# A change to a kernel

A Trainium2 kernel in Tile for eight cores. Each change is traced through the code before it is run; then its result is given, and at the end why.

## The inputs

From the reference program:

~~~python
D_MODEL = 2048
BATCH = 1
SEQ = 256
DEPTH = 1
CHUNK = 64
GLA_HEADS = 4
GLA_DK = D_MODEL // 2 // GLA_HEADS
GLA_DV = D_MODEL // GLA_HEADS
GLA_RANK = 16
GLA_TAU = 16.0
GMLP_BLOCK = 128
GMLP_GROUPS = 4
GMLP_DG = D_MODEL // GMLP_GROUPS
D_FF = ((8 * D_MODEL + 3 * 256 - 1) // (3 * 256)) * 256
PLE_DIM = 256
ALPHA = (2 * DEPTH) ** 0.25
BETA = (8 * DEPTH) ** -0.25
LN_EPS = 1e-5
SPLIT_SIZES = (
    GLA_HEADS * GLA_DK,
    GLA_HEADS * GLA_DK,
    GLA_HEADS * GLA_DV,
    GLA_HEADS * GLA_DV,
    GLA_HEADS * GLA_RANK,
    D_MODEL,
    D_MODEL,
    D_MODEL,
    D_MODEL,
)
D_IN = sum(SPLIT_SIZES)
kernel_name = "hybrid_gla_gmlp_deepnorm_block"
_first_inputs = setup_float32
_narrow_inputs = setup_float32
~~~

The reference program's inputs, by name, type and shape, before any split over the cores:

~~~text
x: bfloat16 [1, 256, 2048]
p: bfloat16 [1, 1, 256, 256]
ln0_g: bfloat16 [2048]
ln0_b: bfloat16 [2048]
w_in: bfloat16 [1, 2048, 14400]
b_in: bfloat16 [1, 14400]
w_f2: bfloat16 [1, 4, 16, 256]
b_f2: bfloat16 [1, 4, 256]
gla_norm_g: bfloat16 [1, 4, 512]
gmlp_ln_g: bfloat16 [1, 4, 512]
gmlp_ln_b: bfloat16 [1, 4, 512]
w_s: bfloat16 [1, 4, 128, 128]
b_s: bfloat16 [1, 4, 128]
w_o: bfloat16 [1, 2048, 2048]
ln1_g: bfloat16 [1, 2048]
ln1_b: bfloat16 [1, 2048]
w_gu: bfloat16 [1, 2048, 11264]
w_down: bfloat16 [1, 5632, 2048]
w_pg: bfloat16 [1, 2048, 2048]
b_pg: bfloat16 [1, 2048]
w_pu: bfloat16 [1, 256, 2048]
ln2_g: bfloat16 [1, 2048]
ln2_b: bfloat16 [1, 2048]
~~~

## The kernel

This version passes the check below.

~~~python
import numpy as np
from concourse import mybir
import concourse.bass as bass
from concourse import replica_groups as rg
ALL = [list(range(8))]
BF = mybir.dt.bfloat16
F32 = mybir.dt.float32
I32 = mybir.dt.int32
AF = mybir.ActivationFunctionType
OP = mybir.AluOpType
PE_Q, SP_Q, DVE_Q, POOL_Q = (mybir.EngineType.PE, mybir.EngineType.SP, mybir.EngineType.DVE,
                            mybir.EngineType.Pool)
ALPHA = 2.0 ** 0.25
EPS = 1e-5
C8 = ("core_a", "core_b", "hbm")
C4 = ("core_a", "core_b")
def input_shard_spec():
    return {
        "w_f2": (None, C4, None, "hbm"),
        "b_f2": (None, C4, "hbm"),
        "gla_norm_g": (None, C4, "hbm"),
        "gmlp_ln_g": (None, C4, "hbm"),
        "gmlp_ln_b": (None, C4, "hbm"),
        "w_s": (None, C4, None, None),
        "b_s": (None, C4, None),
        "w_o": (None, C8, None),
        "w_down": (None, C8, None),
        "w_pg": (None, None, C8),
        "b_pg": (None, C8),
        "w_pu": (None, None, C8),
    }
def _bf16(a):
    import ml_dtypes
    return np.asarray(a, dtype=ml_dtypes.bfloat16)
def kernel(tc, ins, outs):
    nc = tc.nc
    out = outs[0]
    V, A, G, T = nc.vector, nc.scalar, nc.gpsimd, nc.tensor
    eye = np.eye(128, dtype=np.float32)
    ii = np.arange(128)
    sel8 = (ii[:, None] // 8 == ii[None, :] // 8).astype(np.float32) / 2048.0
    eye_d = nc.inline_tensor(_bf16(eye), name="eye")
    sel_d = nc.inline_tensor(sel8.astype(np.float32), name="sel")
    dmas = []
    window = [1100 * 1024]
    hold = []
    def sync_after(i, j):
        tc.add_manual_dep(i.ins, j.ins.name,
                          mybir.DependencyInfo(mybir.DependencyClass.Sync, mybir.DependencyReason.DATA), reason="pace")
    def order_after(i, j):
        tc.add_manual_dep(i.ins, j.ins.name,
                          mybir.DependencyInfo(mybir.DependencyClass.NoSync, mybir.DependencyReason.SCHED_ONLY),
                          reason="order")
    smalls = []
    def wdma(out_ap, in_ap, small=1):
        i = nc.sync.dma_start(out=out_ap, in_=in_ap)
        if hold:
            j = hold.pop()
            if j is not None:
                sync_after(i, j)
        size = 2 * int(np.prod(out_ap.shape))
        for j, n in reversed(dmas):
            size += n
            if size > window[0]:
                sync_after(i, j)
                break
        dmas.append((i, 2 * int(np.prod(out_ap.shape))))
        for _ in range(min(small, len(smalls))):
            nc.sync.dma_start(out=smalls[0][0], in_=smalls[0][1])
            smalls.pop(0)
        return i
    def sdma(out_ap, in_ap):
        smalls.append((out_ap, in_ap))
    import contextlib
    with contextlib.ExitStack() as es:
        P = es.enter_context(tc.sbuf_pool(name="main", bufs=1))
        acc = es.enter_context(tc.psum_pool(name="acc", bufs=4))
        aux = es.enter_context(tc.psum_pool(name="aux", bufs=4))
        es.enter_context(tc.manual_schedule(engines={PE_Q, SP_Q, DVE_Q, POOL_Q}))
        def accT(shape, dt=F32, nm="acc"):
            return acc.tile(shape, dt, name=nm, tag="acc")
        def auxT(shape, dt=F32, nm="aux"):
            return aux.tile(shape, dt, name=nm, tag="aux")
        def sb(shape, dt, nm, tag=None):
            return P.tile(shape, dt, name=nm, tag=tag or nm)
        epsr = sb([128, 1], F32, "epsr")
        V.memset(epsr[:], EPS)
        pre = sb([128, 1], F32, "pre")
        A.activation(pre[:], epsr[:], AF.Sqrt)
        mhalf = sb([128, 2], F32, "mhalf")
        V.memset(mhalf[:], -0.5)
        ones = sb([128, 128], BF, "ones")
        V.memset(ones[:], 1.0)
        I_t = sb([128, 128], BF, "eye_s")
        SEL_t = sb([128, 128], F32, "sel_s")
        I_bf, SEL = I_t[:], SEL_t[:]
        GB = [sb([128, 2, 256], BF, "GB%d" % i) for i in range(3)]
        def gb_src(src):
            return src.rearrange("(n f) -> n f", f=256).unsqueeze(0).broadcast_to([16, 8, 256])
        xs = sb([128, 2, 256], BF, "xs")
        w_in = ins["w_in"][0]
        b_in = ins["b_in"]
        wv = sb([128, 16, 272], BF, "wv", "Swv")
        wpu = sb([128, 2, 256], BF, "wpu")
        pin = sb([128, 2, 256], BF, "pin")
        x_own = ins["x"][0].rearrange("(b q) d -> q b d", b=2)
        for arm in tc.SwitchCoreId([SP_Q], n=128):
            r = arm.logical % 8
            nc.sync.dma_start(out=xs[:], in_=x_own[r * 16:r * 16 + 16].rearrange("t b (n f) -> (t n) b f", f=256))
            nc.sync.dma_start(out=SEL_t[:], in_=sel_d[:, :])
            for q in range(2):
                if q == 1:
                    nc.sync.dma_start(out=GB[0][:, 0, :], in_=gb_src(ins["ln0_g"]))
                    nc.sync.dma_start(out=GB[0][:, 1, :], in_=gb_src(ins["ln0_b"]))
                    nc.sync.dma_start(out=I_t[:], in_=eye_d[:, :])
                    nc.sync.dma_start(out=pin[:], in_=ins["p"][0, 0].rearrange("(b p) n -> p b n", p=128))
                    nc.sync.dma_start(out=wpu[:], in_=ins["w_pu"][0].rearrange("(k p) n -> p k n", p=128))
                    nc.sync.dma_start(out=wv[:, :, 256:272], in_=w_in[:, (r // 2) * 16 + 6144:(r // 2) * 16 + 6160]
                                      .rearrange("(k p) n -> p k n", p=128))
                k0, k1 = (0, 8) if q == 0 else (8, 12)
                nc.sync.dma_start(out=wv[:, k0:k1, 0:256],
                                  in_=w_in[k0 * 128:k1 * 128, r * 256 + 2048:r * 256 + 2304]
                                  .rearrange("(k p) n -> p k n", p=128))
        pid = nc.sync.partition_id()
        MSK_t = sb([128, 128], BF, "msk_s")
        MSK = MSK_t[:]
        EYE_t = sb([128, 128], F32, "eyef_s")
        EYEF = EYE_t[:]
        G.memset(MSK, 1.0)
        G.memset(MSK_t[0:64, 64:128], 0.0)
        def wload(t, c0, base, ncol, step, n_dma=4, small=1):
            kk = 16 // n_dma
            for q in range(n_dma):
                wdma(t[:, q * kk:(q + 1) * kk, c0:c0 + ncol],
                     w_in[q * kk * 128:(q + 1) * kk * 128, bass.ds(pid * step + base, ncol)]
                     .rearrange("(k p) n -> p k n", p=128), small)
        def wcols(nm, base, ncol, step, n_dma=4):
            t = sb([128, 16, ncol], BF, nm, "S" + nm)
            wload(t, 0, base, ncol, step, n_dma)
            return t
        brow = sb([128, 528], BF, "brow")
        V.memset(brow[:], 0.0)
        bs = sb([128, 128], BF, "bs")
        V.memset(bs[:], 0.0)
        vA = sb([3, 128], BF, "vA")
        vB = sb([12, 128], BF, "vB")
        wf2 = sb([16, 128], BF, "wf2")
        ws = sb([128, 128], BF, "ws")
        sdma(brow[0:1, 0:256], b_in[:, bass.ds(pid * 256 + 2048, 256)])
        sdma(brow[0:1, 256:272], b_in[:, bass.ds((pid // 2) * 16 + 6144, 16)])
        for o_, i_ in smalls:
            nc.sync.dma_start(out=o_, in_=i_)
        smalls.clear()
        def rsqrt(v, n, nm):
            y = sb([128, n], F32, nm + "_y")
            G.tensor_tensor(y[:], v, mhalf[:, 0:n], op=OP.pow)
            return y
        def pair(dst, src, nm):
            with tc.collective(replica_groups=ALL, shared_outs=[dst], sems=1, alternate_barrier_sems=True,
                               stream=nm) as cc:
                (r,) = cc.sems
                for arm in tc.SwitchCoreId([mybir.EngineType.Pool], n=128):
                    pi = rg.get_cc_xor_peer_info(arm.logical, 1)
                    cc.remote_dma(dst, src, remote_sem=r, pid=pi.peer_pid, routing_id=pi.peer_routing_id,
                                  dma_engine_mask=pi.peer_dma_mask)
                    cc.wait_inc(r, bin(pi.peer_dma_mask).count("1"), acquire=[dst])
        def bcast(dst, src, stream=None, **kw):
            with tc.collective(replica_groups=ALL, shared_outs=[dst], sems=1, stream=stream) as cc:
                (r,) = cc.sems
                inc = cc.remote_dma_broadcast_einops(dst, src, remote_sem=r, **kw)
                cc.wait_inc(r, inc, acquire=[dst])
        def to_rank0(dst, src, stream):
            with tc.collective(replica_groups=ALL, shared_outs=[dst[:]], sems=1, stream=stream) as cc:
                (s,) = cc.sems
                for arm in tc.SwitchCoreId([mybir.EngineType.Pool], n=128):
                    r = arm.logical % 8
                    if r:
                        pi = rg.get_cc_xor_peer_info(arm.logical, r)
                        cc.remote_dma(dst[:, r, :], src[:], remote_sem=s, pid=pi.peer_pid,
                                      routing_id=pi.peer_routing_id, dma_engine_mask=pi.peer_dma_mask)
                    else:
                        n = sum(bin(rg.get_cc_xor_peer_info(arm.logical + q, q).peer_dma_mask).count("1")
                                for q in range(1, 8))
                        cc.wait_entry_barrier(synchronizes=[dst[:]])
                        cc.wait_inc(s, n, acquire=[dst[:]])
        onesf = sb([128, 256], F32, "onesf")
        V.memset(onesf[:], 1.0)
        seg = [0, 128, 256, 512]
        KT = sb([128, 768], BF, "KT")
        V.memset(KT[:], 0.0)
        fT = [sb([128, 6, 128], BF, "fT%d" % b) for b in range(2)]
        for b in range(2):
            V.memset(fT[b][64:128, 5, :], 0.0)
        warm_ps = auxT([128, 128], F32, "warm")
        def warm(n):
            for _ in range(n):
                T.matmul(warm_ps[:], lhsT=ones[:], rhs=ones[:], start=True, stop=True)
        hO = [sb([128, 256], BF, "hO%d" % b) for b in range(2)]
        hT = [sb([128, 8, 256], BF, "hT%d" % b) for b in range(2)]
        def to_feat(dst, y, between=None):
            pT = auxT([128, 2, 128], BF, "pT")
            for g2 in range(2):
                T.transpose(pT[:, g2, :], y[:, g2 * 128:(g2 + 1) * 128], I_bf)
            if between:
                between()
            return V.tensor_copy(dst.rearrange("p (t n g) -> p g t n", g=2, n=8),
                                 pT[:].rearrange("p g (t n) -> p g t n", n=8))
        pu = sb([128, 2, 256], BF, "pu")
        pTs = sb([128, 2, 256], BF, "pTs")
        def ple_t():
            pT_ = auxT([128, 2, 256], BF, "ppT")
            for kb in range(2):
                for b in range(2):
                    T.transpose(pT_[:, kb, b * 128:(b + 1) * 128], pin[:, b, kb * 128:(kb + 1) * 128], I_bf)
            order_after(A.activation(pre[:], epsr[:], AF.Softplus), A.copy(pTs[:], pT_[:]))
        def ple_up():
            pup = auxT([128, 2, 256], F32, "pup")
            for cb in range(2):
                for kb in range(2):
                    T.matmul(pup[:, cb, :], lhsT=wpu[:, kb, cb * 128:(cb + 1) * 128], rhs=pTs[:, kb, :],
                             start=kb == 0, stop=kb == 1)
            V.tensor_scalar(pu[:], pup[:], 0.5 / ALPHA, None, op0=OP.mult)
        warm(22)
        y0 = [None, None]
        ln0 = []
        for b in range(2):
            s1 = sb([128, 16], F32, "ln0s1%d" % b)
            s2 = sb([128, 16], F32, "ln0s2%d" % b)
            rr = V.reduce_sum(s1[:, 0:1], xs[:, b, :], axis=mybir.AxisListType.X)
            junk = sb([128, 256], BF, "j0%d" % b)
            A.activation(junk[:], xs[:, b, :], AF.Square, accum_out=s2[:, 0:1])
            ln0.append((s1, s2, rr))
        p20 = []
        for b in range(2):
            s1, s2, rr = ln0[b]
            p20.append(auxT([128, 2], F32, "p20"))
            T.matmul(p20[b][:, 0:1], lhsT=SEL, rhs=s1[:, 0:1], start=True, stop=True)
            T.matmul(p20[b][:, 1:2], lhsT=SEL, rhs=s2[:, 0:1], start=True, stop=True)
        warm(8)
        st0 = []
        for b in range(2):
            st0.append((sb([128, 2], F32, "me0%d" % b), sb([128, 1], F32, "nv0%d" % b),
                        sb([128, 1], F32, "sd0%d" % b), sb([128, 256], F32, "t0%d" % b),
                        sb([128, 256], BF, "y0%d" % b)))
        def ln0_stat(b):
            me0, nv0, sd0, t0, y = st0[b]
            V.tensor_copy(me0[:], p20[b][:])
            V.tensor_scalar(nv0[:], me0[:, 0:1], me0[:, 0:1], me0[:, 1:2], op0=OP.mult, op1=OP.subtract)
            return A.activation(sd0[:], nv0[:], AF.Sqrt, scale=-1.0, bias=epsr[:])
        def ln0_y(b):
            me0, nv0, sd0, t0, y = st0[b]
            V.scalar_tensor_tensor(t0[:], xs[:, b, :], me0[:, 0:1], GB[0][:, 0, :], op0=OP.subtract, op1=OP.mult)
            V.reciprocal(sd0[:], sd0[:])
            V.scalar_tensor_tensor(y[:], t0[:], sd0[:, 0:1], GB[0][:, 1, :], op0=OP.mult, op1=OP.add)
        ln0_stat(0)
        ln0_y(0)
        sq_last = ln0_stat(1)
        for b in range(2):
            if b:
                ln0_y(1)
            cp = to_feat(hO[b][:], st0[b][4])
            hold.insert(0, cp)
            bcast(hT[b][:], hO[b][:], stream="g%d" % b, repeat="R p f -> S p R f")
            if b == 0:
                ple_t()
                warm(12)
        ple_up()
        warm(4)
        V.tensor_copy(EYEF, I_bf)
        SEL8 = sb([128, 128], F32, "sel8")
        V.tensor_scalar(SEL8[:], SEL, 256.0, None, op0=OP.mult)
        gzln = sb([128, 2, 256], BF, "gzln")
        pid_a = nc.scalar.partition_id()
        def adma(out_ap, in_ap, after):
            order_after(nc.scalar.dma_start(out=out_ap, in_=in_ap), after)
        kq_base = lambda p: (p % 2) * 1024 + (p // 2) * 256
        adma(vA[0:2, :], b_in[0, bass.ds(kq_base(pid_a), 256)].rearrange("(k p) -> k p", p=128), sq_last)
        adma(vA[2:3, :], ins["b_f2"][0], sq_last)
        adma(wf2[:], ins["w_f2"][0, 0], sq_last)
        sdma(brow[0:1, 272:528], b_in[:, bass.ds(pid * 256 + 8256, 256)])
        wkq = sb([128, 16, 256], BF, "wkq")
        wdma(wv[:, 12:16, 0:256], w_in[1536:2048, bass.ds(pid * 256 + 2048, 256)].rearrange("(k p) n -> p k n", p=128),
             small=0)
        for k0, k1 in ((0, 4), (4, 8), (8, 12), (12, 16)):
            wdma(wkq[:, k0:k1, :], w_in[k0 * 128:k1 * 128, bass.ds(kq_base(pid), 256)].rearrange("(k p) n -> p k n", p=128))
        for i, base in enumerate((4096, 6208, 10304, 12352)):
            sdma(vB[2 * i:2 * i + 2, :], b_in[0, bass.ds(pid * 256 + base, 256)].rearrange("(k p) -> k p", p=128))
        wz = wcols("wz", 8256, 256, 256)
        sdma(vB[8:10, :], ins["gla_norm_g"][0, 0].rearrange("(k p) -> k p", p=128))
        sdma(vB[10:12, :], ins["b_pg"][0].rearrange("(k p) -> k p", p=128))
        sdma(ws[:], ins["w_s"][0, 0])
        sdma(bs[0:1, :], ins["b_s"][0])
        sdma(gzln[:, 0, :], ins["gmlp_ln_g"][0].broadcast_to([128, 256]))
        sdma(gzln[:, 1, :], ins["gmlp_ln_b"][0].broadcast_to([128, 256]))
        wog = wcols("wog", 4096, 256, 256)
        wu = wcols("wu", 6208, 256, 256)
        wga = wcols("wga", 10304, 256, 256)
        wgb = wcols("wgb", 12352, 256, 256)
        window[0] = 900 * 1024
        wo = sb([128, 2, 2048], BF, "wo")
        for cb in range(2):
            for q in range(2):
                wdma(wo[:, cb, q * 1024:(q + 1) * 1024],
                     ins["w_o"][0, cb * 128:(cb + 1) * 128, q * 1024:(q + 1) * 1024])
        for i, n in ((1, "ln1"), (2, "ln2")):
            sdma(GB[i][:, 0, :], gb_src(ins[n + "_g"][0]))
            sdma(GB[i][:, 1, :], gb_src(ins[n + "_b"][0]))
        w_gu = ins["w_gu"][0]
        wgu = sb([128, 16, 1408], BF, "wgu")
        for c0, src, ncol, nd in ((0, 0, 256, 4), (768, 5632, 256, 4), (256, 256, 448, 8), (1024, 5632 + 256, 384, 8),
                                  (704, 5632 + 640, 64, 2)):
            kk = 16 // nd
            for q in range(nd):
                wdma(wgu[:, q * kk:(q + 1) * kk, c0:c0 + ncol],
                     w_gu[q * kk * 128:(q + 1) * kk * 128, bass.ds(pid * 704 + src, ncol)]
                     .rearrange("(k p) n -> p k n", p=128))
        wpg = sb([128, 16, 256], BF, "wpg", "Swz")
        for q in range(4):
            wdma(wpg[:, q * 4:(q + 1) * 4, :],
                 ins["w_pg"][0, q * 512:(q + 1) * 512, :].rearrange("(k p) n -> p k n", p=128))
        wd = [sb([128, 2, 2048], BF, "wd%d" % i, t) for i, t in enumerate(("Swv", "Swog", "Swu"))]
        for g in range(4):
            for i in range(3):
                c = slice(g * 512, (g + 1) * 512)
                if i < 2:
                    wdma(wd[i][:, :, c], ins["w_down"][0, i * 256:(i + 1) * 256, c].rearrange("(k p) n -> p k n", p=128))
                else:
                    wdma(wd[i][:, 0, c], ins["w_down"][0, 512:640, c])
                    wdma(wd[i][0:64, 1, c], ins["w_down"][0, 640:704, c])
        def hk(t, k):
            return t[:].rearrange("p r f -> p (r f)")[:, k::16]
        hooks = []
        def featmm(ps, w, c0, b):
            for k in range(16):
                if k == 12 and hooks:
                    hooks.pop()()
                T.matmul(ps, lhsT=w[:, k, c0:c0 + 128], rhs=hk(hT[b], k), start=k == 0, stop=k == 15)
        def tokmm(ps, w, b0, b, c0=0, n=None):
            n = n or w.shape[2]
            for k in range(16):
                if k == 11 and hooks:
                    hooks.pop()()
                T.matmul(ps, lhsT=hk(hT[b], k), rhs=w[:, k, c0:c0 + n], start=k == 0, stop=False)
            T.matmul(ps, lhsT=ones[:], rhs=brow[:, b0:b0 + n], start=False, stop=True)
        vv = sb([128, 2, 256], BF, "vv")
        fgT = sb([16, 256], BF, "fgT")
        fg = [sb([128, 16], BF, "fg%d" % b) for b in range(2)]
        def fg_t(b):
            pf = auxT([16, 128], BF, "pf")
            T.transpose(pf[:], fg[b][:], I_bf)
            V.tensor_copy(fgT[:, b * 128:(b + 1) * 128], pf[:])
        for b in range(2):
            vp = accT([128, 272], F32, "vp")
            tokmm(vp[:], wv, 0, b)
            V.tensor_copy(fg[b][:], vp[:, 256:272])
            A.copy(vv[:, b, :], vp[:, 0:256])
        vecA = sb([128, 3], F32, "vecA")
        vec = sb([128, 12], F32, "vec")
        half_b = sb([128, 12], F32, "half_b")
        g4 = sb([128, 2], F32, "g4")
        nb2 = sb([128, 1], F32, "nb2")
        def vectors():
            fg_t(0)
            fg_t(1)
            pv = auxT([128, 3], BF, "pvA")
            T.transpose(pv[:], vA[:], I_bf[0:3, 0:3])
            V.tensor_copy(vecA[:], pv[:])
            V.tensor_scalar(nb2[:], vecA[:, 2:3], -1.0, None, op0=OP.mult)
        def vectors_b():
            pv = auxT([128, 12], BF, "pvB")
            T.transpose(pv[:], vB[:], I_bf[0:12, 0:12])
            V.tensor_copy(vec[:], pv[:])
            V.tensor_scalar(half_b[:], vec[:], 0.5, None, op0=OP.mult)
            V.tensor_scalar(g4[:], vec[:, 8:10], 0.25, None, op0=OP.mult)
        gz = sb([128, 2, 256], BF, "gz")
        wsm = sb([128, 128], BF, "wsm")
        send1 = sb([128, 384], BF, "send1")
        recv1 = sb([128, 384], BF, "recv1")
        send2 = sb([128, 2], F32, "send2")
        recv2 = sb([128, 2], F32, "recv2")
        sA, rA = send1[:], recv1[:]
        zs_t = sb([128, 4], F32, "zs_t")
        zr_t = sb([128, 4], F32, "zr_t")
        zst, zr = zs_t[:], zr_t[:]
        zps = {}
        def z_mm(b):
            zps[b] = accT([128, 256], F32, "zp")
            tokmm(zps[b][:], wz, 272, b)
        def z_post(b):
            order_after(A.activation(gz[:, b, :], zps[b][:], AF.Gelu), e_last)
            zs6 = sb([128, 6], F32, "zs6%d" % b)
            V.bn_stats(zs6[:], gz[:, b, :])
            V.bn_aggr(zst[:, 2 * b:2 * b + 2], zs6[:])
        kqp = [accT([128, 2, 128], F32, "kqp%d" % i) for i in range(2)]
        kqs = sb([128, 2, 256], BF, "kqs")
        KQ = [sb([128, 256], BF, n) for n in ("qT", "kT")]
        def kq_mm(blk):
            for b in range(2):
                featmm(kqp[blk][:, b, :], wkq, blk * 128, b)
        def kq_evict(blk):
            V.tensor_scalar(kqs[:, blk, :], kqp[blk][:].rearrange("p a b -> p (a b)"), vecA[:, blk:blk + 1], None,
                            op0=OP.add)
        fp = auxT([128, 256], F32, "fp")
        hooks.append(lambda: T.matmul(fp[:], lhsT=wf2[:], rhs=fgT[:], start=True, stop=True))
        hooks.append(vectors)
        kq_mm(0)
        la = sb([128, 256], F32, "la")
        A.activation(la[:], fp[:], AF.Softplus, scale=-1.0, bias=nb2[:])
        B = sb([128, 256], F32, "Bc")
        V.tensor_tensor_scan(B[:], onesf[:], la[:], 0.0, op0=OP.mult, op1=OP.add)
        Cn = sb([128, 4], F32, "Cn")
        V.tensor_scalar(Cn[:], B[:, 63::64], -1.0 / 16.0, None, op0=OP.mult)
        kq_evict(0)
        kq_mm(1)
        E = sb([128, 768], BF, "E")
        for n in range(4):
            w = 64 * (n + 1)
            e_last = A.activation(E[:, seg[n]:seg[n] + w], B[:, 0:w], AF.Exp, scale=1.0 / 16.0, bias=Cn[:, n:n + 1])
        kq_evict(1)
        with tc.collective(replica_groups=ALL, shared_outs=[KQ[0][:], KQ[1][:]], sems=1, alternate_barrier_sems=True,
                           stream="kq") as cc:
            (r_,) = cc.sems
            for arm in tc.SwitchCoreId([mybir.EngineType.Pool], n=128):
                odd = arm.logical % 2
                n_ = 0
                for x in (1, 0):
                    pi = rg.get_cc_xor_peer_info(arm.logical, x)
                    cc.remote_dma(KQ[odd][:], kqs[:, odd ^ x, :], remote_sem=r_, pid=pi.peer_pid,
                                  routing_id=pi.peer_routing_id, dma_engine_mask=pi.peer_dma_mask)
                    n_ += bin(pi.peer_dma_mask).count("1")
                cc.wait_inc(r_, n_, acquire=[KQ[0][:], KQ[1][:]])
        qT, kT = KQ
        z_mm(0)
        for n in range(4):
            w = 64 * (n + 1)
            V.tensor_tensor(KT[:, seg[n]:seg[n] + w], E[:, seg[n]:seg[n] + w], kT[:, 0:w], op=OP.mult)
        z_post(0)
        ap_ = auxT([128, 384], F32, "ap")
        def a_mm():
            for n in range(4):
                T.matmul(ap_[:, n * 64:(n + 1) * 64], lhsT=KT[:, seg[n]:seg[n] + 128], rhs=qT[:, n * 64:(n + 1) * 64],
                         start=True, stop=True)
            for n in (2, 3):
                T.matmul(ap_[:, 128 + n * 64:192 + n * 64], lhsT=KT[:, seg[n] + 128:seg[n] + 256],
                         rhs=qT[:, n * 64:(n + 1) * 64], start=True, stop=True)
        hooks.append(a_mm)
        z_mm(1)
        sil = [sb([128, 2, 128], BF, "sil%d" % b) for b in range(2)]
        to = [sb([128, 2, 128], BF, "to%d" % b) for b in range(2)]
        ogb = [sb([128, 2, 128], BF, "ogb%d" % b) for b in range(2)]
        ogp = {}
        def og_mm(b, cb):
            if cb == 0:
                ogp[b] = accT([128, 2, 128], F32, "ogp")
            featmm(ogp[b][:, cb, :], wog, cb * 128, b)
        def og_act(b):
            for cb in range(2):
                A.activation(to[b][:, cb, :], ogp[b][:, cb, :], AF.Tanh, scale=0.5, bias=half_b[:, cb:cb + 1])
        def og_post(b):
            for cb in range(2):
                V.tensor_scalar(ogb[b][:, cb, :], ogp[b][:, cb, :], vec[:, cb:1 + cb], None, op0=OP.add)
        def sil_post(b):
            V.scalar_tensor_tensor(sil[b][:], to[b][:], 1.0, ogb[b][:], op0=OP.add, op1=OP.mult)
        V.tensor_scalar(sA, ap_[:], 1.0 / 16.0, None, op0=OP.mult)
        pair(recv1[:], send1[:], "x1")
        z_post(1)
        pair(zr_t[:], zs_t[:], "xz")
        V.tensor_tensor(wsm[:], ws[:], MSK, op=OP.mult)
        wsT = sb([128, 128], BF, "wsT")
        def ws_t():
            pw = auxT([128, 128], BF, "pw")
            T.transpose(pw[:], wsm[:], I_bf)
            V.tensor_copy(wsT[:], pw[:])
        Ab = sb([128, 384], BF, "Ab")
        osq = sb([128, 2, 256], BF, "osq")
        og_ = sb([128, 2, 256], BF, "og_")
        zn = sb([128, 2, 256], BF, "zn")
        def o_mm():
            V.tensor_tensor(Ab[:], sA, rA, op=OP.add)
            op_ = auxT([128, 2, 256], F32, "op")
            for cb in range(2):
                T.matmul(op_[:, cb, :], lhsT=vv[:, 0, cb * 128:(cb + 1) * 128], rhs=Ab[:, 0:256], start=True,
                         stop=False)
                T.matmul(op_[:, cb, 128:256], lhsT=vv[:, 1, cb * 128:(cb + 1) * 128], rhs=Ab[:, 256:384],
                         start=False, stop=True)
            A.activation(osq[:], op_[:], AF.Square)
            return op_
        def og_scale(op_):
            for cb in range(2):
                V.tensor_scalar(og_[:, cb, :], op_[:, cb, :], g4[:, cb:cb + 1], None, op0=OP.mult)
        zmv = sb([128, 2, 2], F32, "zmv")
        zd = sb([128, 4], F32, "zd")
        zv = sb([128, 2], F32, "zv")
        ors = {}
        def z_var():
            V.tensor_tensor(zd[:], zst, zr, op=OP.subtract)
            V.tensor_tensor(zmv[:].rearrange("p a b -> p (a b)"), zst, zr, op=OP.add)
            V.scalar_tensor_tensor(zv[:], zd[:, 0::2], 0.25, zd[:, 0::2], op0=OP.mult, op1=OP.mult)
            V.tensor_scalar(zmv[:], zmv[:], 0.5, None, op0=OP.mult)
            V.scalar_tensor_tensor(zv[:], zv[:], EPS, zmv[:, :, 1], op0=OP.add, op1=OP.add)
        def z_rs():
            ors["z"] = rsqrt(zv[:], 2, "zrs")
        def z_norm(b):
            V.tensor_scalar(zn[:, b, :], gz[:, b, :], zmv[:, b, 0:1], ors["z"][:, b:b + 1],
                            op0=OP.subtract, op1=OP.mult)
            V.tensor_tensor(zn[:, b, :], zn[:, b, :], gzln[:, 0, :], op=OP.mult)
            V.tensor_tensor(zn[:, b, :], zn[:, b, :], gzln[:, 1, :], op=OP.add)
        def o_stats():
            ssp = auxT([128, 2], F32, "ssp")
            for b in range(2):
                for cb in range(2):
                    T.matmul(ssp[:, b:b + 1], lhsT=osq[:, cb, b * 128:(b + 1) * 128], rhs=ones[:, 0:1],
                             start=cb == 0, stop=cb == 1)
            V.tensor_scalar(send2[:], ssp[:], 1.0 / 512.0, EPS / 2.0, op0=OP.mult, op1=OP.add)
            pair(recv2[:], send2[:], "x2")
        def o_rs():
            ov = sb([128, 2], F32, "ov")
            V.tensor_tensor(ov[:], send2[:], recv2[:], op=OP.add)
            ors["o"] = rsqrt(ov[:], 2, "ors")
        mT = [sb([128, 2, 128], BF, "mT%d" % b) for b in range(2)]
        def pieces(nm, tag):
            return [[sb([128, 8, 128], BF, "%s%d%d" % (nm, b, g), "%s%d%d" % (tag, b, g)) for g in range(2)]
                    for b in range(2)]
        sd, rv = pieces("sd", "sx"), pieces("rv", "rx")
        gu = [sb([128, 2, 128], BF, "gu%d" % b) for b in range(2)]
        ta = [sb([128, 2, 128], BF, "ta%d" % b) for b in range(2)]
        tb = [sb([128, 2, 128], BF, "tb%d" % b) for b in range(2)]
        Pm = [sb([128, 2, 128], BF, "Pm%d" % b) for b in range(2)]
        yb = [sb([128, 2, 128], BF, "yb%d" % b) for b in range(2)]
        gps = {}
        def gate(w, nm, b, half=None):
            for cb in range(2) if half is None else (half,):
                if cb == 0:
                    gps[nm, b] = accT([128, 2, 128], F32, nm)
                featmm(gps[nm, b][:, cb, :], w, cb * 128, b)
        def u_part(b, half=None):
            gate(wu, "up", b, half)
            for cb in range(2) if half != 0 else ():
                A.activation(gu[b][:, cb, :], gps["up", b][:, cb, :], AF.Gelu, bias=vec[:, 2 + cb:3 + cb])
        def ga_part(b, half=None):
            gate(wga, "gap", b, half)
            for cb in range(2) if half != 0 else ():
                A.activation(ta[b][:, cb, :], gps["gap", b][:, cb, :], AF.Tanh, scale=0.5,
                             bias=half_b[:, 4 + cb:5 + cb])
        def spatial(b):
            sgp = auxT([128, 2, 128], F32, "sgp")
            for cb in range(2):
                T.matmul(sgp[:, cb, :], lhsT=ones[:], rhs=bs[:], start=True, stop=False)
                T.matmul(sgp[:, cb, :], lhsT=zn[:, b, cb * 128:(cb + 1) * 128], rhs=wsT[:], start=False, stop=True)
            gps["sg", b] = sgp
        def y_pre(b):
            V.scalar_tensor_tensor(yb[b][:], gu[b][:], 0.5, gps["sg", b][:], op0=OP.mult, op1=OP.mult)
        def gla_pre(b):
            V.tensor_tensor(Pm[b][:], og_[:, :, b * 128:(b + 1) * 128], sil[b][:], op=OP.mult)
        def gla_pre2(b):
            V.scalar_tensor_tensor(Pm[b][:], ta[b][:], 1.0, Pm[b][:], op0=OP.add, op1=OP.mult)
        def gla_rs(b):
            rbp = auxT([128, 128], F32, "rbp")
            T.matmul(rbp[:], lhsT=ors["o"][:, b:b + 1].broadcast_to([128, 128]), rhs=EYEF, start=True, stop=True)
            gps["rb", b] = rbp
        def gla_mul(b):
            V.tensor_tensor(Pm[b][:], Pm[b][:], gps["rb", b][:].unsqueeze(1).broadcast_to([128, 2, 128]), op=OP.mult)
        def gb_part(b, half):
            ps = accT([128, 128], F32, "gbp")
            featmm(ps[:], wgb, half * 128, b)
            A.activation(tb[b][:, half, :], ps[:], AF.Tanh, scale=0.5, bias=half_b[:, 6 + half:7 + half])
        def m_out(b, cb):
            V.scalar_tensor_tensor(yb[b][:, cb, :], tb[b][:, cb, :], 1.0, yb[b][:, cb, :], op0=OP.add, op1=OP.mult)
            V.tensor_tensor(mT[b][:, cb, :], Pm[b][:, cb, :], yb[b][:, cb, :], op=OP.add)
        def evict_send(dst, ps, n0, nn, use_v):
            o = dst[:].rearrange("p s (t n) -> p s t n", n=8)[:, :, :, n0:n0 + nn]
            i = ps[:].rearrange("p k (s t) -> p s t k", t=16)
            if use_v:
                V.tensor_scalar(o, i, 1.0 / ALPHA, None, op0=OP.mult)
            else:
                A.mul(o, i, 1.0 / ALPHA)
        def send(src, dst, nm):
            bcast(dst[:], src[:], stream=nm, rearrange="R p S f -> S p R f")
        def wo_piece(b, g2):
            for n0 in (0, 4):
                ps = accT([128, 4, 128], F32, "wops")
                for j in range(4):
                    nb = 2 * (n0 + j) + g2
                    for cb in range(2):
                        T.matmul(ps[:, j, :], lhsT=wo[:, cb, nb * 128:(nb + 1) * 128], rhs=mT[b][:, cb, :],
                                 start=cb == 0, stop=cb == 1)
                evict_send(sd[b][g2], ps, n0, 4, n0 == 0)
            send(sd[b][g2], rv[b][g2], "a%d%d" % (b, g2))
        def wo_late():
            ps = [[accT([128, 4, 128], F32, "wops") for q in range(2)] for g2 in range(2)]
            def part(cb, g2):
                for q in range(2):
                    for j in range(4):
                        nb = 2 * (4 * q + j) + g2
                        T.matmul(ps[g2][q][:, j, :], lhsT=wo[:, cb, nb * 128:(nb + 1) * 128], rhs=mT[1][:, cb, :],
                                 start=cb == 0 and j == 0, stop=cb == 1 and j == 3)
            part(0, 0)
            part(0, 1)
            for g2 in range(2):
                part(1, g2)
                for q in range(2):
                    evict_send(sd[1][g2], ps[g2][q], 4 * q, 4, q == 0)
                send(sd[1][g2], rv[1][g2], "a1%d" % g2)
        class Red:
            pass
        def red_sum(r, nm, terms, g2):
            if g2 == 0:
                r.nm = nm
                r.pr = {}
                r.bn = sb([128, 2, 6], F32, nm + "bn")
                r.mv = sb([128, 2], F32, nm + "mv")
            r.pr[g2] = auxT([128, 128], F32, nm + "pr%d" % g2)
            for j, (l, rr) in enumerate(terms):
                T.matmul(r.pr[g2][:], lhsT=l, rhs=rr, start=j == 0, stop=j == len(terms) - 1)
            V.bn_stats(r.bn[:, g2, :], r.pr[g2][:])
            if g2:
                V.bn_aggr(r.mv[:], r.bn[:].rearrange("p a b -> p (a b)"))
                V.scalar_tensor_tensor(r.mv[:, 1:2], r.mv[:, 0:1], r.mv[:, 0:1], r.mv[:, 1:2], op0=OP.mult, op1=OP.add)
        def red_norm(r, g, bb, sqrt=False, between=None):
            p2 = auxT([128, 2], F32, r.nm + "p2")
            T.matmul(p2[:], lhsT=SEL8[:], rhs=r.mv[:], start=True, stop=True)
            me = sb([128, 2], F32, r.nm + "me")
            if sqrt:
                V.tensor_copy(me[:], p2[:])
            else:
                V.tensor_copy(me[:, 0:1], p2[:, 0:1])
                V.tensor_scalar(me[:, 1:2], p2[:, 1:2], EPS / ALPHA ** 2, None, op0=OP.add)
            v = sb([128, 1], F32, r.nm + "v")
            V.scalar_tensor_tensor(v[:], me[:, 0:1], me[:, 0:1], me[:, 1:2], op0=OP.mult, op1=OP.subtract, reverse1=True)
            t = sb([128, 256], F32, r.nm + "t", "lnt")
            y = sb([128, 256], BF, r.nm + "y")
            if sqrt:
                rs = sb([128, 1], F32, r.nm + "rs")
                A.activation(rs[:], v[:], AF.Sqrt, bias=epsa[:])
            else:
                rs = rsqrt(v[:], 1, r.nm + "rs")
            for g2 in range(2):
                c = slice(g2 * 128, (g2 + 1) * 128)
                V.scalar_tensor_tensor(t[:, c], r.pr[g2][:], me[:, 0:1], g[:, c], op0=OP.subtract, op1=OP.mult)
            if sqrt:
                V.reciprocal(rs[:], rs[:])
            if between:
                between()
            V.scalar_tensor_tensor(y[:], t[:], rs[:, 0:1], bb, op0=OP.mult, op1=OP.add)
            return y
        epsa = sb([128, 1], F32, "epsa")
        V.memset(epsa[:], EPS / ALPHA ** 2)
        h1O = [sb([128, 256], BF, "h1O%d" % b) for b in range(2)]
        h1T = [sb([128, 8, 256], BF, "h1T%d" % b, "hy%d" % b) for b in range(2)]
        red = {}
        def ln1_sum(b, g2):
            if g2 == 0:
                red[b] = Red()
            red_sum(red[b], "l1%d" % b, [(hO[b][:, g2::2], I_bf)] + [(rv[b][g2][:, R, :], I_bf) for R in range(8)], g2)
        def ln1_stat(b):
            red[b].y = red_norm(red[b], GB[1][:, 0, :], GB[1][:, 1, :],
                                between=(lambda: gla_pre2(1)) if b == 0 else None)
        def ln1_out(b):
            if b == 0:
                to_feat(h1O[b][:], red[b].y, lambda: m_out(1, 0))
            else:
                to_feat(h1O[b][:], red[b].y)
            bcast(h1T[b][:], h1O[b][:], stream="b%d" % b, repeat="R p f -> S p R f")
        sd2, rv2 = pieces("sdf", "sx"), pieces("rvf", "rx")
        sdp = [sb([128, 8, 32], BF, "sdp%d" % b) for b in range(2)]
        rvp = [sb([128, 8, 32], BF, "rvp%d" % b) for b in range(2)]
        def gu_group(b, cg, at={}):
            ps = accT([128, 4, 128], F32, "gups")
            if cg < 2:
                cols = [c + (2 * cg + j) * 128 for c in (0, 768) for j in range(2)]
            else:
                cols = [512, 768 + 512, 640]
            for j, c in enumerate(cols):
                if j in at:
                    at[j]()
                for k in range(16):
                    T.matmul(ps[:, j, :], lhsT=wgu[:, k, c:c + 128], rhs=hk(h1T[b], k), start=k == 0, stop=k == 15)
            sg = sb([128, 2, 128], BF, "sg%d%d" % (b, cg), "sg%d" % cg)
            if cg < 2:
                A.activation(sg[:], ps[:, 0:2, :], AF.Silu)
                V.tensor_tensor(fT[b][:, 2 * cg:2 * cg + 2, :], sg[:], ps[:, 2:4, :], op=OP.mult)
            else:
                A.activation(sg[:, 0, :], ps[:, 0, :], AF.Silu)
                A.activation(sg[0:64, 1, :], ps[0:64, 2, :], AF.Silu)
                V.tensor_tensor(fT[b][:, 4, :], sg[:, 0, :], ps[:, 1, :], op=OP.mult)
                V.tensor_tensor(fT[b][0:64, 5, :], sg[0:64, 1, :], ps[64:128, 2, :], op=OP.mult)
        def pg_group(b):
            pg = accT([128, 2, 128], F32, "pgps")
            for cb in range(2):
                for k in range(16):
                    T.matmul(pg[:, cb, :], lhsT=wpg[:, k, cb * 128:(cb + 1) * 128], rhs=hk(h1T[b], k),
                             start=k == 0, stop=k == 15)
            tg = sb([128, 2, 128], BF, "tg%d" % b, "tg")
            for cb in range(2):
                A.activation(tg[:, cb, :], pg[:, cb, :], AF.Tanh, scale=0.5, bias=half_b[:, 10 + cb:11 + cb])
                V.scalar_tensor_tensor(sdp[b][:, :, cb::2],
                                       tg[:, cb, :].rearrange("p (s t) -> p s t", t=16), 1.0,
                                       pu[:, cb, b * 128:(b + 1) * 128].rearrange("p (s t) -> p s t", t=16),
                                       op0=OP.add, op1=OP.mult)
            bcast(rvp[b][:], sdp[b][:], stream="e%d" % b, rearrange="R p S f -> S p R f")
        def wd_piece(b, g2, n0):
            for m0, nn in ((n0, 4),) if g2 == 0 or n0 == 0 else ((4, 2), (6, 2)):
                ps = accT([128, nn, 128], F32, "wdps")
                for j in range(nn):
                    nb = 2 * (m0 + j) + g2
                    for kt in range(6):
                        T.matmul(ps[:, j, :], lhsT=wd[kt // 2][:, kt % 2, nb * 128:(nb + 1) * 128],
                                 rhs=fT[b][:, kt, :], start=kt == 0, stop=kt == 5)
                evict_send(sd2[b][g2], ps, m0, nn, m0 in (0, 6) if g2 else m0 == 0)
            if n0 == 4:
                send(sd2[b][g2], rv2[b][g2], "c%d%d" % (b, g2))
        yall = [sb([128, 8, 256], BF, "yall%d" % b, ("Swga", "Swgb")[b]) for b in range(2)]
        plts = {}
        def ple_sum(b):
            plt = plts[b] = sb([128, 2, 128], BF, "plt%d" % b)
            V.tensor_copy(plt[:].rearrange("p g (t r) -> p g t r", r=8),
                          rvp[b][:].rearrange("p r (t g) -> p g t r", g=2))
        def ln2_sum(b, g2):
            if g2 == 0:
                red[b + 2] = Red()
            red_sum(red[b + 2], "l2%d" % b, [(h1O[b][:, g2::2], I_bf), (plts[b][:, g2, :], I_bf)] +
                    [(rv2[b][g2][:, R, :], I_bf) for R in range(8)], g2)
        def ln2_out(b):
            y = red_norm(red[b + 2], GB[2][:, 0, :], GB[2][:, 1, :], sqrt=b == 1)
            to_rank0(yall[b], y, "d%d" % b)
            o3 = out[0, b * 128:(b + 1) * 128, :].rearrange("t d -> (t d)").rearrange("(r p f) -> p r f", r=8, p=128)
            nc.sync.dma_start(out=o3[:, 0, :], in_=y[:])
            nc.sync.dma_start(out=o3[:, 1:8, :], in_=yall[b][:, 1:8, :])
        og_mm(0, 0)
        hooks.append(vectors_b)
        og_mm(0, 1)
        og_act(0)
        ws_t()
        u_part(0, 0)
        op_ = o_mm()
        og_post(0)
        hooks.append(o_stats)
        u_part(0, 1)
        z_var()
        z_rs()
        sil_post(0)
        og_scale(op_)
        gla_pre(0)
        ga_part(0)
        o_rs()
        z_norm(0)
        gla_pre2(0)
        og_mm(1, 0)
        gb_part(0, 0)
        gb_part(0, 1)
        spatial(0)
        gla_rs(0)
        y_pre(0)
        gla_mul(0)
        og_mm(1, 1)
        m_out(0, 0)
        m_out(0, 1)
        z_norm(1)
        og_act(1)
        wo_piece(0, 0)
        wo_piece(0, 1)
        og_post(1)
        sil_post(1)
        u_part(1)
        spatial(1)
        gla_rs(1)
        y_pre(1)
        gla_pre(1)
        gla_mul(1)
        ln1_sum(0, 0)
        ga_part(1, 0)
        ln1_sum(0, 1)
        ga_part(1, 1)
        ln1_stat(0)
        gb_part(1, 0)
        hooks.append(lambda: ln1_out(0))
        gb_part(1, 1)
        m_out(1, 1)
        wo_late()
        gu_group(0, 0)
        gu_group(0, 1, {0: lambda: ln1_sum(1, 0), 1: lambda: ln1_sum(1, 1), 3: lambda: ln1_stat(1)})
        gu_group(0, 2, {1: lambda: ln1_out(1)})
        for bb in range(2):
            V.memset(yall[bb][:], 0.0)
        V.memset(wd[2][64:128, 1, :], 0.0)
        pg_group(0)
        gu_group(1, 0)
        for g2 in range(2):
            for n0 in (0, 4):
                wd_piece(0, g2, n0)
        ple_sum(0)
        gu_group(1, 1)
        gu_group(1, 2, {1: lambda: ln2_sum(0, 0), 2: lambda: ln2_sum(0, 1)})
        ln2_out(0)
        pg_group(1)
        wd_piece(1, 0, 0)
        wd_piece(1, 0, 4)
        ple_sum(1)
        wd_piece(1, 1, 0)
        wd_piece(1, 1, 4)
        warm(6)
        ln2_sum(1, 0)
        warm(16)
        ln2_sum(1, 1)
        ln2_out(1)
~~~

## The check

Each version is built for the chip and then run in the instruction-level simulator with its race detector on. The run must end, and the outputs must be finite and agree with the reference within bounds. A version can fail by a data race, a semaphore race, a deadlock, NaN or inf, wrong values, a read of memory that it has not written, or a refusal by the build. The simulator fills memory that was never written with NaN and refuses most reads of bytes that still belong to an earlier tile. Tile gives a tile its slot at its first write; tiles of one tag take their slots in the order in which the code first writes them, while other ready work may be reordered; a deadlock over slots is found when the kernel is built.

## Change 1, to the kernel above

~~~diff
--- before.py
+++ after.py
@@ -332,14 +332,14 @@
         hooks = []
         def featmm(ps, w, c0, b):
             for k in range(16):
-                if k == 12 and hooks:
-                    hooks.pop()()
+                if hooks and k == hooks[-1][0]:
+                    hooks.pop()[1]()
                 T.matmul(ps, lhsT=w[:, k, c0:c0 + 128], rhs=hk(hT[b], k), start=k == 0, stop=k == 15)
         def tokmm(ps, w, b0, b, c0=0, n=None):
             n = n or w.shape[2]
             for k in range(16):
-                if k == 11 and hooks:
-                    hooks.pop()()
+                if hooks and k == hooks[-1][0]:
+                    hooks.pop()[1]()
                 T.matmul(ps, lhsT=hk(hT[b], k), rhs=w[:, k, c0:c0 + n], start=k == 0, stop=False)
             T.matmul(ps, lhsT=ones[:], rhs=brow[:, b0:b0 + n], start=False, stop=True)
         vv = sb([128, 2, 256], BF, "vv")
@@ -401,8 +401,8 @@
             V.tensor_scalar(kqs[:, blk, :], kqp[blk][:].rearrange("p a b -> p (a b)"), vecA[:, blk:blk + 1], None,
                             op0=OP.add)
         fp = auxT([128, 256], F32, "fp")
-        hooks.append(lambda: T.matmul(fp[:], lhsT=wf2[:], rhs=fgT[:], start=True, stop=True))
-        hooks.append(vectors)
+        hooks.append((12, lambda: T.matmul(fp[:], lhsT=wf2[:], rhs=fgT[:], start=True, stop=True)))
+        hooks.append((12, vectors))
         kq_mm(0)
         la = sb([128, 256], F32, "la")
         A.activation(la[:], fp[:], AF.Softplus, scale=-1.0, bias=nb2[:])
@@ -443,7 +443,7 @@
             for n in (2, 3):
                 T.matmul(ap_[:, 128 + n * 64:192 + n * 64], lhsT=KT[:, seg[n] + 128:seg[n] + 256],
                          rhs=qT[:, n * 64:(n + 1) * 64], start=True, stop=True)
-        hooks.append(a_mm)
+        hooks.append((11, a_mm))
         z_mm(1)
         sil = [sb([128, 2, 128], BF, "sil%d" % b) for b in range(2)]
         to = [sb([128, 2, 128], BF, "to%d" % b) for b in range(2)]
@@ -653,8 +653,7 @@
                 red[b] = Red()
             red_sum(red[b], "l1%d" % b, [(hO[b][:, g2::2], I_bf)] + [(rv[b][g2][:, R, :], I_bf) for R in range(8)], g2)
         def ln1_stat(b):
-            red[b].y = red_norm(red[b], GB[1][:, 0, :], GB[1][:, 1, :],
-                                between=(lambda: gla_pre2(1)) if b == 0 else None)
+            red[b].y = red_norm(red[b], GB[1][:, 0, :], GB[1][:, 1, :])
         def ln1_out(b):
             if b == 0:
                 to_feat(h1O[b][:], red[b].y, lambda: m_out(1, 0))
@@ -727,14 +726,14 @@
             nc.sync.dma_start(out=o3[:, 0, :], in_=y[:])
             nc.sync.dma_start(out=o3[:, 1:8, :], in_=yall[b][:, 1:8, :])
         og_mm(0, 0)
-        hooks.append(vectors_b)
+        hooks.append((12, vectors_b))
         og_mm(0, 1)
         og_act(0)
         ws_t()
         u_part(0, 0)
         op_ = o_mm()
         og_post(0)
-        hooks.append(o_stats)
+        hooks.append((12, o_stats))
         u_part(0, 1)
         z_var()
         z_rs()
@@ -747,11 +746,10 @@
         gla_pre2(0)
         og_mm(1, 0)
         gb_part(0, 0)
+        hooks.append((8, lambda: (spatial(0), gla_rs(0))))
         gb_part(0, 1)
-        spatial(0)
-        gla_rs(0)
+        gla_mul(0)
         y_pre(0)
-        gla_mul(0)
         og_mm(1, 1)
         m_out(0, 0)
         m_out(0, 1)
@@ -767,33 +765,36 @@
         y_pre(1)
         gla_pre(1)
         gla_mul(1)
+        ga_part(1, 0)
         ln1_sum(0, 0)
-        ga_part(1, 0)
         ln1_sum(0, 1)
+        hooks.append((13, lambda: ln1_stat(0)))
         ga_part(1, 1)
-        ln1_stat(0)
+        gla_pre2(1)
         gb_part(1, 0)
-        hooks.append(lambda: ln1_out(0))
+        hooks.append((6, lambda: ln1_out(0)))
         gb_part(1, 1)
         m_out(1, 1)
         wo_late()
         gu_group(0, 0)
-        gu_group(0, 1, {0: lambda: ln1_sum(1, 0), 1: lambda: ln1_sum(1, 1), 3: lambda: ln1_stat(1)})
+        gu_group(0, 1, {1: lambda: ln1_sum(1, 0), 2: lambda: ln1_sum(1, 1), 3: lambda: ln1_stat(1)})
         gu_group(0, 2, {1: lambda: ln1_out(1)})
         for bb in range(2):
             V.memset(yall[bb][:], 0.0)
         V.memset(wd[2][64:128, 1, :], 0.0)
         pg_group(0)
         gu_group(1, 0)
+        gu_group(1, 1)
         for g2 in range(2):
             for n0 in (0, 4):
                 wd_piece(0, g2, n0)
         ple_sum(0)
-        gu_group(1, 1)
-        gu_group(1, 2, {1: lambda: ln2_sum(0, 0), 2: lambda: ln2_sum(0, 1)})
+        gu_group(1, 2)
+        ln2_sum(0, 0)
+        pg_group(1)
+        ln2_sum(0, 1)
+        wd_piece(1, 0, 0)
         ln2_out(0)
-        pg_group(1)
-        wd_piece(1, 0, 0)
         wd_piece(1, 0, 4)
         ple_sum(1)
         wd_piece(1, 1, 0)
~~~

### Trace

1. The diff, hunk by hunk.
 - `featmm`/`tokmm`: the hook position moves from fixed 12 or 11 into a tuple `(k, fn)` on the list `hooks`.
 - `fp`, `vectors` (12), `a_mm` (11), `vectors_b`, `o_stats` (12): re-pushed as tuples.
 - `ln1_stat`: loses its `between`, so `gla_pre2(1)` leaves it (`Pm[1]`, `ta[1]`).
 - `spatial(0)`, `gla_rs(0)`: become a hook at k=8 of `gb_part(0, 1)` (two `aux` tiles); `gla_mul(0)` precedes `y_pre(0)`.
 - `ga_part(1, 0)` precedes `ln1_sum(0, 0)`; `ln1_stat(0)` is a hook at 13 of `ga_part(1, 1)`; `gla_pre2(1)` follows; `ln1_out(0)` moves to k=6.
 - `gu_group(0, 1)`: `ln1_sum(1, *)` at j=1, 2 instead of 0, 1.
 - Tail: `gu_group(1, 1)` before `wd_piece(0, ...)`; `ln2_sum(0, *)`, `pg_group(1)`, `wd_piece(1, 0, 0)`, `ln2_out(0)` reordered. Streams `e1` and `d0` swap.

2. Does every hook fire exactly once, in the right call? `hooks.pop()` takes the last entry. For `kq_mm(0)` the list is [(12, fp), (12, vectors)]. With b=0, k=12 pops `vectors`; the single `if` cannot fire again at k=13. With b=1, k=12 pops the `fp` matmul, after `fgT` was written. `z_mm(1)` is one `tokmm`, and k=11 fires `a_mm`. `og_mm(0, 1)`, `u_part(0, 1)`, `gb_part(0, 1)`, `ga_part(1, 1)` and `gb_part(1, 1)` each make one `featmm` call over k=0..15, and 12, 12, 8, 13, 6 all lie in range. Each list is empty again before the next push. No tuple is called as a function, since both call sites use `[1]`.

3. Does a matmul hooked into an open accumulation disturb it? `gb_part(0, 1)` accumulates into an `acc` tile; at k=8 `spatial(0)` writes `sgp` and `gla_rs(0)` writes `rbp`, both `aux` tiles. Live tiles occupy different padded banks. The Trainium skill's PSUM page gives the reach of `first_mm` as the bank holding the output, on the quadrants written, so the bits of `gbp` stay set for k=8..15. The same holds for `p2` at k=13 beside `gap`, and the transposes at k=6 beside `gbp`.

4. Are the inputs of the k=8 hook written? `zn[:, 0]` comes from `z_norm(0)`, `wsT` from `ws_t()`, `ors["o"]` from `o_rs()`, and `EYEF` early on; all are called before `gb_part(0, 0)`. The dictionary entries `gps["sg", 0]` and `gps["rb", 0]` are set inside the hook, before `gla_mul(0)` and `y_pre(0)` look them up. These two write different buffers, `Pm[0]` and `yb[0]`, so exchanging them alters no value. `Pm[0]` already had `gla_pre(0)` and `gla_pre2(0)`.

5. `gla_pre2(1)` reads `ta[1]`, whose two halves are written by ACT only when `ga_part(1, 1)` finishes (`range(2) if half != 0`). Had it remained in `ln1_stat`, the hook at k=13 would have traced the read before that write. The diff removes it there and calls it after `ga_part(1, 1)`. `Pm[1]` then receives `gla_pre`, `gla_mul`, `gla_pre2`, then `m_out(1, 0)` in the k=6 hook, then `m_out(1, 1)`. Nothing is lost and nothing is applied twice.

6. Does `m_out(1, 0)` at k=6 come too soon? It reads `tb[1][:, 0, :]` from `gb_part(1, 0)`, a complete earlier call, and `yb[1]` from `y_pre(1)`. The half written by the call now open is read only by `m_out(1, 1)` afterwards. `red[0].y` was set at the k=13 hook, earlier.

7. Can the `aux` slots deadlock? There are four slots, but `warm_ps` is written by `warm(22)` and again by `warm(16)` near the end, so three rotate.
 - Around the k=8 hook: `op` is freed by its Square and `og_scale`, `ssp` by the write of `send2`; both DVE readers precede. `sgp0`, `rbp0` need two.
 - Next, `sgp1`, `rbp1` come after `gla_mul(0)`, `y_pre(0)` on DVE. `pr0` is the third. `pr1` and `p2` reuse slots freed by `y_pre(1)`, `gla_mul(1)`, both ahead of `bn_stats` in DVE order. Peak is pr0, pr1, p2: three.
 - `pT` for `ln1_out(0)` needs a slot freed by the `me` copies or the two `t` writes, traced in `ln1_stat(0)` before it. None of these needs a later PE instruction; the `rsqrt` on Pool needs only `v`.
 - l11: pr0, pr1, p2 within `gu_group(0, 1)`; `pT` follows at j=1 of the next group.
 - l20: pr0 lives across `pg_group(1)`, pr1 across `wd_piece(1, 0, 0)`, then p2: three again. l21 starts after `ln2_out(0)`.

8. The `acc` slots: `gap` now opens before `ln1_sum(0, *)`, but those sums use `aux` only, so no `acc` tile is requested until `gbp`. In the tail, `gups` of `gu_group(1, 1)` is freed by its Silu and the DVE product, both traced before the `wdps` evictions. Hence no `acc` release waits on a later PE instruction.

9. Could in-order DVE or Pool queues wait in a circle? At k=13, PE's `p2` matmul waits for `r.mv`, which waits for `rv[0]`, from `wo_piece(0, *)` sends issued earlier on all cores. DVE's preceding `gla_mul(1)` and `y_pre(1)` depend on `u_part(1)`, `spatial(1)` and `gla_rs(1)`, earlier PE work. `gla_pre2(1)` behind the norm holds only later DVE work. PE reaches `gb_part(1, 0)` without needing it.

10. The collectives at the tail: e0, c00, c01, e1, d0, c10, c11, d1 on every rank, in identical order. Stream names remain distinct. `e1` writes `rvp[1]` from `sdp[1]`, buffers untouched by `d0`. Rank 0 waits in `d0` for seven senders, each of which reaches `d0` from work (`c00`, `c01`, `e1`) that precedes it on rank 0 too. `ln2_sum(0, *)` reads `plts[0]` from `ple_sum(0)` and `rv2[0]` acquired by c00, c01.

11. Shared SBUF tags: `lnt` is written by l10, l11, l20, l21 in that order on DVE, each after the prior `y`. `sg1` passes from (0,1) to (1,1), freed by the (0,1) product. `tg` passes from b=0 to b=1 after `pg_group(0)`. `rv2[0][g]` follows `rv[0][g]`, whose last reader is `ln1_sum(0, g)`, far earlier. `fT[1]` is a separate tile from `fT[0]`, so `gu_group(1, 1)` ahead of `wd_piece(0, ...)` overwrites nothing. `wd[2]`'s memset still precedes its first use.

12. Shifting `ln1_sum(1, 0)` and `(1, 1)` to j=1, 2 keeps both before `ln1_stat(1)` at j=3; cg=1 has four columns, so all three fire.

13. Weighing: no fault followed from any step. The riskiest new access is the `ta[1]` read by `gla_pre2(1)`, closed by its call standing after `ga_part(1, 1)`; next is `aux` pressure, at three of three free slots and closed by DVE order. The forecast is that the version completes with right values.

Verdict before the run: it passes the check (chance of passing: 90 in 100).

### Result

The version passed the check.

## Why change 1 passed

A near version read memory that it had not written, or went out of bounds:

~~~text
concourse.bass_interp.WorkerFailure: Worker process crashed during simulation: 1 (exit code 1), 2 (exit code 1), 3 (exit code 1), 4 (exit code 1), 5 (exit code 1), 6 (exit code 1), 7 (exit code 1), 8 (exit code 1)
Worker 1 raised RuntimeError: Attempt to read data for sbuf tensor ta1_2806 (id: 120) accessed memory that's uninitialized
(The other workers' errors are in this exception's `raised`, and on stderr.)
~~~

From that version to this one:

~~~diff
--- before.py
+++ after.py
@@ -654,6 +654,5 @@
             red_sum(red[b], "l1%d" % b, [(hO[b][:, g2::2], I_bf)] + [(rv[b][g2][:, R, :], I_bf) for R in range(8)], g2)
         def ln1_stat(b):
-            red[b].y = red_norm(red[b], GB[1][:, 0, :], GB[1][:, 1, :],
-                                between=(lambda: gla_pre2(1)) if b == 0 else None)
+            red[b].y = red_norm(red[b], GB[1][:, 0, :], GB[1][:, 1, :])
         def ln1_out(b):
             if b == 0:
@@ -772,4 +771,5 @@
         hooks.append((13, lambda: ln1_stat(0)))
         ga_part(1, 1)
+        gla_pre2(1)
         gb_part(1, 0)
         hooks.append((6, lambda: ln1_out(0)))
~~~

The weakest place is the read of `ta[1]` by `gla_pre2(1)`. In `ga_part` the Tanh that writes `ta` runs `for cb in range(2) if half != 0 else ()`, so `ga_part(1, 0)` writes nothing to it, and `ga_part(1, 1)` writes both halves only after its `gate` call, that is, after all sixteen trips of `featmm`. The change fires `ln1_stat(0)` at k=13 inside that very call. A `gla_pre2(1)` left in `ln1_stat` as `between` would therefore be issued before any write of `ta[1]`.

This version drops the `between` argument and calls `gla_pre2(1)` on the line after `ga_part(1, 1)`. Those are the only lines by which the near version differs, and its message lists all eight workers as crashed and prints worker 1's error, which names `ta1_2806`, "uninitialized". The message names only the tensor, but `gla_pre2(1)` is the reader, since no other line of the kernel reads `ta[1]`. The rule comes from the code's order and the message: a read traced ahead of the first write gets no dependency on it.

In the starting kernel `ln1_stat(0)` stood after `ga_part(1, 1)`, which protected the same `between`. Later users of `Pm[1]`, the two `m_out(1, ...)` calls, still come after `gla_pre2(1)`.

On a chip. No chip run of this version is shown, and a pass in the simulator leaves that open.

The trace in hindsight. The forecast was right. Step 5 decided it: it traced the write of `ta[1]` to the end of `ga_part(1, 1)` and said what leaving the call in the k=13 hook would do, which the near version's run bears out. One clause of step 10 is loose: rank 0 does not wait in `d0` for the seven senders' data, because `cc.wait_inc` only declares the count and holds no engine; the later read of `yall[0]` by the output DMA waits for it. The step's conclusion stands. The pass also settles, for the simulator, the doubts over the `aux` slots in step 7, the `acc` slots in step 8 and the swapped streams `e1` and `d0` in step 10. No step rested on left-out lines.

To carry over. When a callback moves into a hook that fires partway through another call, check each buffer it reads, nested callbacks included, against writes that this outer call makes only after its loop ends.
